# A change to a kernel

A Trainium2 kernel in raw Bass. Each change is traced through the code before it is run; then its result is given, and at the end why.

## The inputs

From the reference program:

~~~python
D_MODEL = 1024
BATCH = 1
SEQ = 512
DEPTH = 2
N_META = 16
CHUNK = 128
EPS = 1e-6
SSD_HEADS = 16
SSD_HEAD_DIM = 64
SSD_INNER = SSD_HEADS * SSD_HEAD_DIM
SSD_GROUPS = 4
SSD_STATE = 128
SSD_CONV = 4
SSD_XBC = SSD_INNER + 2 * SSD_GROUPS * SSD_STATE
RET_HEADS = 4
RET_QK_DIM = 256
RET_V_DIM = 256
RET_QK_WIDTH = RET_HEADS * RET_QK_DIM
RET_WIDTH = RET_HEADS * RET_V_DIM
SB_HEADS = 16
SB_HEAD_DIM = 64
SB_WIDTH = SB_HEADS * SB_HEAD_DIM
LRU_WIDTH = 1024
LRU_BLOCKS = 8
LRU_BLOCK = LRU_WIDTH // LRU_BLOCKS
LRU_CONV = 4
LRU_C = 8.0
FFN_DIM = 2816
FFN_CONV = 3
MIX0_IN = SSD_INNER + SSD_XBC + SSD_HEADS + 2 * RET_QK_WIDTH + 2 * RET_WIDTH
MIX0_OUT = SSD_INNER + RET_WIDTH
MIX1_IN = 3 * SB_WIDTH + 2 * LRU_WIDTH
MIX1_OUT = SB_WIDTH + LRU_WIDTH
kernel_name = 'hybrid_ssd_retention_stickbreak_rglru_block'
~~~

The reference program's inputs, by name, type and shape:

~~~text
x: float32 [1, 512, 1024]
meta_tokens: float32 [16, 1024]
l0_mix_norm: float32 [1024]
l0_w_in: float32 [1024, 7184]
l0_ssd_conv_w: float32 [4, 2048]
l0_ssd_conv_b: float32 [2048]
l0_ssd_dt_bias: float32 [16]
l0_ssd_a_log: float32 [16]
l0_ssd_d: float32 [16]
l0_ssd_norm: float32 [1024]
l0_ret_norm: float32 [1024]
l0_w_out: float32 [2048, 1024]
l0_ffn_norm: float32 [1024]
l0_ffn_w_in: float32 [1024, 5632]
l0_ffn_conv_w: float32 [3, 5632]
l0_ffn_conv_b: float32 [5632]
l0_ffn_w_out: float32 [2816, 1024]
l1_mix_norm: float32 [1024]
l1_w_in: float32 [1024, 5120]
l1_lru_conv_w: float32 [4, 1024]
l1_lru_conv_b: float32 [1024]
l1_lru_wa: float32 [8, 128, 128]
l1_lru_ba: float32 [1024]
l1_lru_wx: float32 [8, 128, 128]
l1_lru_bx: float32 [1024]
l1_lru_lambda: float32 [1024]
l1_w_out: float32 [2048, 1024]
l1_ffn_norm: float32 [1024]
l1_ffn_w_in: float32 [1024, 5632]
l1_ffn_conv_w: float32 [3, 5632]
l1_ffn_conv_b: float32 [5632]
l1_ffn_w_out: float32 [2816, 1024]
final_norm: float32 [1024]
~~~

## The kernel

This version passes the check below. Parts that the changes do not touch are left out, as marked.

~~~python
import concourse.bass as bass
from concourse import mybir
from contextlib import ExitStack
P = 128
D_MODEL, SEQ, N_META = 1024, 512, 16
T = SEQ + N_META
H2 = T // 2
FROM_MIX1, FROM_CONV1, FROM_OUT = 12, 14, N_META
KD = D_MODEL // P
EPS = 1e-6
SSD_HEADS, SSD_GROUPS, HEAD = 16, 4, 64
HPG = SSD_HEADS // SSD_GROUPS
RET_HEADS = 4
SB_SCALE = HEAD ** -0.5
# ... lines 15 to 19 left out
NT = 5
SZ = [P, P, P, P, T - 4 * P]
WJ = [T - P * j for j in range(NT)]
OFF = [sum(WJ[:j]) for j in range(NT)]
CAUSAL = sum(WJ)
FULL = OFF[4]
PIECES = [(0, 0, 512, 0, 0, 0), (0, 512, 16, 1, 0, 512), (1, 128, 400, 1, 16, 528),
          (2, 256, 272, 2, 0, 928), (3, 384, 144, 2, 272, 1200), (4, 512, 16, 2, 416, 1344)]
BANKS = [(0, 512, 0), (1, 416, 512), (2, 416, 928)]
RET_PIECES = [(0, 0, 288, 0, 0, 0), (0, 288, 240, 1, 0, 288), (1, 128, 400, 2, 0, 528),
# ... lines 30 to 41 stand in the diff
                  ("ssd_cw", 64), ("ssd_cb", 16), ("ssd_norm", 8), ("ret_norm", 8),
                  ("f0_cw", 3 * 2 * KF), ("f0_cb", 2 * KF), ("f1_cw", 3 * 2 * KF), ("f1_cb", 2 * KF),
                  ("lru_cw", 32), ("lru_cb", 8), ("lru_ba", 8), ("lru_bx", 8), ("lru_lam", 8),
                  ("ssd_d", 16), ("ssd_dtb", 1), ("ssd_alog", 1)]:
    COLS[_name] = _n
    _n += _k
NCOL = _n
NORMS = ("mix0", "ffn0", "mix1", "ffn1", "final")
# ... lines 50 to 65 left out
class Chain:
    def __init__(self, eng, sem):
        self.eng, self.sem, self.base, self.n = eng, sem, 0, 0
    def link(self, ins):
        ins.then_inc(self.sem, 1)
        self.n += 1
        self.eng.wait_ge(self.sem, self.base + self.n)
# ... lines 73 to 78 left out
def build(nc, x_h, vec_h, cst_h, dec_h, w_dt, w_ssd, w_ret, w_out0, w_fi0, w_fo0, w_l1, w_out1, w_fi1, w_fo1,
# ... lines 80 to 83 left out
    with ctx:
        def sb(name, shape, dt=f32, where=ctx):
            return where.enter_context(nc.sbuf_tensor(name, shape, dt))
        def sem(name):
            return ctx.enter_context(nc.semaphore(name))
        hT = sb("hT", [P, KD, T])
        hn_hi = sb("hn_hi", [P, KD, T], f32r)
        hn_lo = sb("hn_lo", [P, KD, T], f32r)
        raw = [sb(f"raw{s}", [P, KH * P]) for s in range(2)]
        whi = [sb(f"whi{s}", [P, KH * P], f32r) for s in range(2)]
        wlo = [sb(f"wlo{s}", [P, KH * P], f32r) for s in range(2)]
        vec = sb("vec", [P, NCOL])
# ... lines 96 to 102 stand in the diff
        acc = sb("acc", [P, T])
        rstd = sb("rstd", [P, T])
        eps_col = sb("eps_col", [P, 1])
        hb = sb("hb", [P, 2, 8])
        nsp, nspt = sb("nsp", [P, 8]), sb("nspt", [P, 8])
        frs = sb("frs", [P, 4])
        idle_g, idle_v, idle_a = (sb(n, [P, 6]) for n in ("idle_g", "idle_v", "idle_a"))
        def scope():
            return ExitStack()
        with scope() as mix:
# ... lines 113 to 117 left out
            with scope() as s1:
# ... lines 119 to 124 left out
                cbs = sb("cbs", [P, CAUSAL], f32, s1)
                dec = [sb(f"dec{s}", [P, CAUSAL], f32, s1) for s in range(HPG)]
# ... lines 127 to 132 left out
            with scope() as s2:
# ... lines 134 to 137 left out
                sdec = sb("sdec", [P, CAUSAL], f32, s2)
# ... lines 139 to 143 left out
            with scope() as s3:
                qs = [sb(f"qs{s}", [P, T], f32, s3) for s in range(2)]
                ks = [sb(f"ks{s}", [P, T], f32, s3) for s in range(2)]
                q_turned, k_turned = (sb(n, [P, T], f32, s3) for n in ("q_turned", "k_turned"))
                vs, gt, xc, tr = vr[:, 0, :], vr[:, 1, :], gr[:, 0, :], gr[:, 1, :]
                ubx = ub[:, 0, :]
                gw = [sb(f"gw{s}", [P, 2 * P], f32, s3) for s in range(2)]
                sv_tok = [sb(f"sv_tok{s}", [P, NT, P], f32, s3) for s in range(2)]
                lbuf = sb("lbuf", [P, CAUSAL], f32, s3)
                spb = sb("spb", [P, CAUSAL], f32, s3)
                sp_hi = sb("sp_hi", [P, CAUSAL], f32r, s3)
                sp_lo = sb("sp_lo", [P, CAUSAL], f32r, s3)
                later = sb("later", [P, LATER], f32, s3)
                spare = slice(KD * P, KH * P)
                later_hi = (whi[0][:, spare], sb("later_hi", [P, 416], f32r, s3)[:], whi[1][:, spare])
                later_lo = (wlo[0][:, spare], sb("later_lo", [P, 416], f32r, s3)[:], wlo[1][:, spare])
                wts = [sb(f"wts{s}", [P, CAUSAL], f32, s3) for s in range(2)]
# ... lines 161 to 173 left out
        sp_ = ctx.enter_context(nc.psum_tensor("small", [P, 4, 512], f32))
# ... lines 175 to 217 left out
        z_done, l_done, spf_done, suf_done, wb_done, w_done, pv_done = (
            sem(n) for n in ("z_done", "l_done", "spf_done", "suf_done", "wb_done", "w_done", "pv_done"))
# ... lines 220 to 224 left out
        prep_done, spl_done, spl_ln, zero_done = sem("prep_done"), sem("spl_done"), sem("spl_ln"), sem("zero_done")
        block = ctx.enter_context(nc.Block())
        @block.sync
        def _(sp):
# ... lines 229 to 253 left out
            def turn_heads(i, b):
                if isinstance(i, int) and i == 0:
                    sp.wait_ge(zero_done, 1)
                for c, src, dst in ((0, qs[b % 2], q_turned), (1, ks[b % 2], k_turned)):
# ... lines 258 to 260 left out
                    for e in range(2):
                        sp.dma_start(dst[HEAD * (1 - e):HEAD * (2 - e), :],
                                     src[HEAD * e:HEAD * (e + 1), :]).then_inc(turned_in, 16)
# ... lines 264 to 290 left out
            for c in range(KD):
                sp.wait_ge(final_done, c + 1)
                sp.dma_start(out[:, c, :], yT[:, c, N_META:T]).then_inc(out_done, 16)
            sp.wait_ge(out_done, 16 * KD)
        @block.tensor
        def _(pe):
            def gemm(w, t, rhs_hi, rhs_lo, k0=0, kt=KD, first=True, last=True, ready=None, after=None, t0=0,
# ... lines 298 to 304 left out
                for k in range(kt):
                    if ready is not None:
                        pe.wait_ge(ready[0], ready[1] + k0 + k + 1)
                    cols = slice(k * P, (k + 1) * P)
                    for n, (wp, rp) in enumerate(((whi, rhs_hi), (whi, rhs_lo), (wlo, rhs_hi))):
                        for h, q0, width in pieces:
                            ins = pe.matmul(psum[:, h, 0:width], wp[w.par][:, cols], rp[:, k0 + k, q0:q0 + width],
                                            start=first and k == 0 and n == 0,
                                            stop=last and k == kt - 1 and n == 2)
# ... lines 314 to 328 left out
            def to_tokens(src, bank0, done):
                for i in range(NT):
                    for c in range(2):
                        ins = pe.transpose(sp_[0:SZ[i], bank0 + i // 2, (i % 2) * 256 + c * P:(i % 2) * 256 + (c + 1) * P],
                                           src[:, c, P * i:P * i + SZ[i]], ident)
                ins.then_inc(done, 1)
            def causal(keys, queries, done, pieces):
                for j, q0, n, b, c0, _ in pieces:
                    for d, (kk, qq) in enumerate(zip(keys, queries)):
                        ins = pe.matmul(sp_[0:SZ[j], b, c0:c0 + n], kk[:, P * j:P * j + SZ[j]], qq[:, q0:q0 + n],
# ... lines 339 to 345 left out
            for c in range(6):
                hgemm(At(6, 0, W_SSD + c), At(6, 0, T_SSD + c), after=norm_first if c == 0 else None)
                if c == 2:
                    pe.wait_ge(cs_done, 1)
                    for n, src in enumerate((dtx, csr)):
                        for i in range(NT):
                            ins = pe.transpose(sp_[0:SZ[i], 2, 80 * n + 16 * i:80 * n + 16 * i + 16],
                                               src[:, P * i:P * i + SZ[i]], ident[0:16, 0:16])
                    ins.then_inc(dtT_done, 1)
            pe.wait_ge(dtok_done, 1)
            def ssd_small(g, step):
# ... lines 357 to 360 left out
                if step == 1:
                    pe.wait_ge(xdt_done, g + 1)
                    causal([xcv[:, 2, :]], [xcv[:, 3, :]], cb_done, PIECES)
                if step in (3, 4):
                    ssd_values(g, step - 3)
            def ssd_values(g, c):
                pe.wait_ge(m_done, HPG * g + 2 * c + 2)
                for j in range(NT):
                    for q0, n, b in SSD_OUT[c]:
                        at, skip = max(q0, P * j), max(P * j - q0, 0)
                        if skip >= n:
                            continue
                        for e in range(2):
                            rows = slice(HEAD * e, HEAD * (e + 1))
                            ins = pe.matmul(sp_[rows, b, skip:n], x_dt[0:SZ[j], j, P * c + HEAD * e:P * c + HEAD * (e + 1)],
                                            dec[2 * c + e][0:SZ[j], OFF[j] + at - P * j:OFF[j] + q0 + n - P * j],
                                            start=j == 0, stop=P * (j + 1) >= min(q0 + n, T), skip_group_check=True)
# ... lines 378 to 385 left out
            def ssd_stage(g):
                for c in range(6):
                    later = c == 0 and not (isinstance(g, int) and g < 2)
                    hgemm(At(6, g, W_SSD + c), At(6, g, T_SSD + c), after=ssd_back(g - 2) if later else None)
# ... lines 390 to 393 left out
            def ret_values(c):
                for j in range(NT):
                    for q0, n, b in MIXED[c]:
                        at, skip = max(q0, P * j), max(P * j - q0, 0)
                        if skip < n:
                            ins = pe.matmul(sp_[:, b, skip:n], v_tok[0:SZ[j], j, c * P:(c + 1) * P],
                                            sdec[0:SZ[j], OFF[j] + at - P * j:OFF[j] + q0 + n - P * j], start=j == 0,
                                            stop=P * (j + 1) >= min(q0 + n, T), skip_group_check=True)
# ... lines 402 to 436 left out
            def project(wb, tb, rhs_hi, rhs_lo, kt, ready, per=2, t0=0):
                def tile(i, s, first_pair):
                    for kh in range(per):
                        gemm(At(2 * per, i, wb + per * s + kh), At(2, i, tb + s), rhs_hi, rhs_lo, k0=kh * kt, kt=kt,
                             first=kh == 0, last=kh == per - 1, ready=ready if first_pair and s == 0 else None,
# ... lines 442 to 449 left out
                    hgemm(At(2, 0, wb + s), At(2, 0, tb + s), ready=(nlo_done, KD * n) if s == 0 else None,
                          after=norm_behind(n) if s == 0 else None, t0=t0)
                with pe.Fori(1, KF) as i:
                    for s in range(2):
                        hgemm(At(2, i, wb + s), At(2, i, tb + s), t0=t0)
            project(W_OUT0 + KD, T_OUT0 + KD, y_hi, y_lo, KD, (ylo_done, KD), per=1)
            ffn_in(W_FI0, T_FI0, 1)
            project(W_FO0, T_FO0, hid_hi, hid_lo, KH, (hlo_done, 0))
# ... lines 458 to 476 stand in the diff
                if e == 0:
                    pe.wait_ge(svtok_done, n + 1)
                for k, (bk, c0, w, at) in enumerate(OWN_BANKS):
                    pe.wait_ge(sphi_done, 3 * head + k + 1)
                    pe.matmul(sp_[:, bk, c0:c0 + w], neg_r[:, 0, :], sp_hi[:, at:at + w], start=False, stop=True,
                              skip_group_check=True)
                pe.wait_ge(spf_done, head + 1)
                for bk, c0, w, at in OWN_BANKS:
                    pe.matmul(sp_[:, bk, c0:c0 + w], neg_r[:, 0, :], sp_lo[:, at:at + w], start=False, stop=True,
                              skip_group_check=True)
                pe.wait_ge(lathi_done, 3 * head + 3)
                for bk, c0, w, _, part in LATER_BANKS:
                    pe.matmul(sp_[:, bk, c0:c0 + w], neg_r[:, 1, :], later_hi[part][:, 0:w], start=False, stop=True,
                              skip_group_check=True)
                pe.wait_ge(latlo_done, 3 * head + 3)
                for bk, c0, w, _, part in LATER_BANKS:
                    ins = pe.matmul(sp_[:, bk, c0:c0 + w], neg_r[:, 1, :], later_lo[part][:, 0:w], start=False,
                                    stop=True, skip_group_check=True)
                ins.then_inc(suf_done, 1)
            def head_rows(e):
                return slice(HEAD * e, HEAD * (e + 1))
            def values_first(n, b):
# ... lines 499 to 513 stand in the diff
                wait_count(pe, w_done, n)
                pe.wait_ge(xc_done, n + 1)
                pe.wait_ge(gw_in[b], 16 * (half_n + 1))
                for gate, pieces in enumerate(GATE_PIECES):
                    for t0, w, bk, c0 in pieces:
                        ins = pe.matmul(sp_[:, bk, c0:c0 + w], gw[b][:, gate * P:(gate + 1) * P], xc[:, t0:t0 + w],
                                        start=True, stop=True, skip_group_check=True)
                ins.then_inc(gates_done, 1)
            def v_out(n):
                wait_count(pe, ysb_done, n - 1)
# ... lines 524 to 530 stand in the diff
                n = 2 * i + b
                before = not (isinstance(n, int) and n == 0)
                if (unit, k) == (0, 3) and before:
                    suffix(n - 1, 1)
                if (unit, k) == (1, 2):
                    gates(n, b, i)
                if (unit, k) == (1, 5):
                    pe.wait_ge(tri_done, n + 1)
# ... lines 539 to 578 left out
            def token_sums(src, first=False, last=False):
                for i in range(4):
                    at = N_META + P * i
                    ins = pe.matmul(sp_[:, 0, i:i + 1], src[:, at:at + P], ones[:, 0:1], start=first and i == 0,
                                    stop=last, skip_group_check=True)
                if last:
# ... lines 585 to 588 left out
            token_sums(sq[:, 1, :], last=True)
            pe.wait_ge(finv_done, 1)
            for i in range(4):
                ins = pe.matmul(sp_[:, 1, P * i:P * (i + 1)], frs[:, i:i + 1].to_broadcast([P, P]), ident, start=True,
# ... lines 593 to 595 left out
        def _(act):
            ch = Chain(act, a_seq)
            def split_hi(w, kt=KD):
                act.wait_ge(raw_in[w.par], 16 * (w.half + 1))
                wait_count(act, unit_done, w.v - 1)
                act.activation(whi[w.par][:, 0:kt * P], raw[w.par][:, 0:kt * P], ACT.Copy).then_inc(hi_done, 1)
                act.wait_ge(hi_done, w.v + 1)
            def gained(n, m):
                act.activation(hn_hi[:, m, :], hT[:, m, :], ACT.Copy, scale=pcol(NORMS[n], m)).then_inc(nhi_done, 1)
# ... lines 605 to 607 left out
            def root(n):
                act.wait_ge(ssq_done, n + 1)
                act.activation(halves(rstd[:]), sp_[:, 0:2, 0:H2], ACT.Sqrt, scale=1.0 / D_MODEL,
                               bias=eps_col[:, 0:1]).then_inc(root_done, 1)
            act.dma_start(vec[:], vec_h).then_inc(vec_in, 16)
            act.dma_start(cst[:], cst_h[:, 0:5 * P]).then_inc(const_in, 16)
# ... lines 614 to 627 left out
            act.activation(aexp[:], pcol("ssd_alog", rows=16), ACT.Exp).then_inc(aexp_done, 1)
            split_hi(At(6, 0, W_SSD + 2))
            ch.link(act.activation(nspt[:], pcol("lru_lam", 0, 8), ACT.Abs))
            act.wait_ge(dtx_done, 1)
            ch.link(act.activation(dtl, dtx, ACT.Abs))
            act.activation(nspt[:], nspt[:], ACT.Exp, scale=-1.0)
            ch.link(act.activation(dtl, dtl, ACT.Exp, scale=-1.0))
            act.activation(dtl, dtl, ACT.Ln, bias=1.0).then_inc(dtl_done, 1)
            act.activation(nspt[:], nspt[:], ACT.Ln, bias=1.0).then_inc(spl_ln, 1)
# ... lines 637 to 648 left out
            def ssd_small(g, step):
# ... lines 650 to 655 left out
                if step == 2:
                    act.wait_ge(cb_done, g + 1)
                    for b, n, at in BANKS:
                        act.activation(cbs[:, at:at + n], sp_[:, b, 0:n], ACT.Copy)
                    act.activation(cbs[0:SZ[4], FULL:CAUSAL], sp_[0:SZ[4], 2, 416:432], ACT.Copy).then_inc(cbs_done, 1)
# ... lines 661 to 667 left out
                if step == 6:
                    act.wait_ge(ysums_done, g + 1)
                    for h in range(2):
                        ins = act.activation(acc[:, h * H2:(h + 1) * H2], sp_[:, 3 * (1 - h), 0:H2], ACT.Ln,
                                             scale=1.0 / 256, bias=eps_col[:, 0:1])
                    ins.then_inc(yln_done, 1)
                if step == 7:
                    act.wait_ge(yln_done, g + 1)
                    act.activation(acc[:], acc[:], ACT.Exp, scale=-0.5).then_inc(yrs_done, 1)
            def decay(g, h):
                act.wait_ge(arg_done, HPG * g + h + 1)
                e = dec[h]
                act.activation(e[:, 0:FULL], e[:, 0:FULL], ACT.Exp)
                act.activation(e[0:SZ[4], FULL:CAUSAL], e[0:SZ[4], FULL:CAUSAL], ACT.Exp).then_inc(e_done, 1)
# ... lines 682 to 713 left out
            def ret_small(r, step):
                if step == 5:
                    wait_count(act, osum_done, r)
                    for c in range(2):
                        act.wait_ge(o_done, 2 * r + c + 1)
                        for q0, n, b in MIXED[c]:
                            ins = act.activation(osq[:, c, q0:q0 + n], sp_[:, b, 0:n], ACT.Square)
                        ins.then_inc(osq_done, 1)
                    act.activation(idle_a[:, 2:3], eps_col[:], ACT.Ln)
                if step == 6:
                    act.wait_ge(osums_done, r + 1)
                    act.activation(halves(acc[:]), sp_[:, 0:2, 0:H2], ACT.Ln, scale=1.0 / 256,
                                   bias=eps_col[:, 0:1]).then_inc(oln_done, 1)
                    act.wait_ge(oln_done, r + 1)
                    act.activation(acc[:], acc[:], ACT.Exp, scale=-0.5).then_inc(ors_done, 1)
# ... lines 729 to 757 left out
            def y_early(L, wb):
                for k, y in enumerate(EARLY[L]):
# ... lines 760 to 763 left out
                    act.activation(hn_hi[:, k, :], yT[:, y, :], ACT.Copy).then_inc(yhi_done, 1)
                split_hi(At(0, 0, wb + 1))
            def y_late(L, tiles):
                for k in tiles:
                    act.activation(y_hi[:, k, :], yT[:, LATE[L][k], :], ACT.Copy).then_inc(yhi_done, 1)
# ... lines 769 to 776 left out
            def project(wb, tb, kt, n, per=2, following=True):
                def tile(i, s, m, last=False):
                    if per == 1 and not last:
                        split_hi(At(2, i, wb + s + 2))
                    if per == 2 and (following or not last):
                        split_hi(At(4, i, wb + 2 * s + 2), KD if last else kt)
                    if per == 2 and not last:
                        split_hi(At(4, i, wb + 2 * s + 3), kt)
                    if last and not following:
# ... lines 786 to 791 left out
                    else:
                        act.wait_ge(sq_done, KD * n + m + 1)
                        act.activation(hT[:, m, N_META:T], hT[:, m, N_META:T], ACT.Copy,
                                       scale=pcol(NORMS[n], m)).then_inc(fgain_done, 1)
# ... lines 796 to 801 left out
                tile(KD // 2 - 1, 1, KD - 1, last=True)
            def ffn_in(wb, tb, L):
                n = slice(FROM_CONV1 * L, T)
# ... lines 805 to 807 left out
                def hid(i):
                    act.wait_ge(hidf_done, KF * L + i)
                    act.activation(hid_hi[:, i - 1, n], hidf[:, n], ACT.Copy).then_inc(hhi_done, 1)
# ... lines 811 to 825 left out
            split_hi(At(0, 0, W_OUT0 + KD + 1))
            project(W_OUT0 + KD, T_OUT0 + KD, KD, 1, per=1)
            split_hi(At(2, 0, W_FI0 + 1))
            root(1)
            ffn_in(W_FI0, T_FI0, 0)
            project(W_FO0, T_FO0, KH, 2)
            split_hi(At(10, 0, W_L1 + 1))
            root(2)
# ... lines 834 to 855 stand in the diff
                    act.activation(later_hi[part][:, 0:w], later[:, at:at + w], ACT.Copy).then_inc(lathi_done, 1)
            def load_exp():
                act.activation(idle_a[:, 0:1], eps_col[:], ACT.Exp)
# ... lines 859 to 870 stand in the diff
                for gate, dst in enumerate((tr, ti)):
                    for t0, w, bk, c0 in GATE_PIECES[gate]:
                        ins = act.activation(dst[:, t0:t0 + w], sp_[:, bk, c0:c0 + w], ACT.Tanh, scale=0.5,
                                             bias=hb_col(gate, n))
                ins.then_inc(tri_done, 1)
                wait_count(act, ylru_done, n)
                act.wait_ge(tri_done, n + 1)
                act.activation(lt[:], tr, ACT.Tanh, scale=nsp_col(n), bias=nsp_col(n))
                act.activation(la, tr, ACT.Exp, scale=nsp_col(n), bias=nsp_col(n)).then_inc(la_done, 1)
                act.wait_ge(gu_done, n + 1)
                act.activation(ge, ge, ACT.Tanh, scale=GELU_C).then_inc(gth_done, 1)
            def l1_v(n, b):
                act.wait_ge(tvs_done, n + 1)
                wait_count(act, pv_done, n - 1)
                act.activation(sv_tok[b][:, 0:4, :], sp_[:, 3, :].rearrange("p (i c) -> p i c", c=P),
# ... lines 886 to 892 stand in the diff
                act.activation(yT[:, n, 0:N_META], sp_[:, 1, FIRST], ACT.Copy)
            def l1_heads_out(n):
                act.wait_ge(pv_done, n + 1)
                act.activation(yT[:, n, N_META:T], sp_[:, 3, :], ACT.Copy).then_inc(ysb_done, 1)
            def hb_col(gate, n):
                return hb[:, gate, bass.ds(n, 1)]
            def nsp_col(n):
                return nsp[:, bass.ds(n, 1)]
            for c in range(1, 5):
                split_hi(At(10, 0, W_L1 + c + 1))
            def lru_root(n):
                act.wait_ge(lb_done, n + 1)
                act.activation(lb[:], lb[:], ACT.Sqrt, scale=0.25).then_inc(root1_done, 1)
                load_exp()
            def l1_block(i, b, out=0, following=6, turn=None):
# ... lines 908 to 932 left out
                def last():
# ... lines 934 to 936 left out
                soft(n, 1, last)
# ... lines 938 to 964 left out
            act.activation(frs[:], sp_[:, 0, 0:4], ACT.Sqrt, scale=1.0 / D_MODEL,
                           bias=eps_col[:, 0:1]).then_inc(froot_done, 1)
        @block.vector
        def _(ve):
            ch = Chain(ve, v_seq)
            def split_lo(w, kt=KD):
                ve.wait_ge(hi_done, w.v + 1)
                n = slice(0, kt * P)
                ve.tensor_tensor(wlo[w.par][:, n], raw[w.par][:, n], whi[w.par][:, n].bitcast(f32),
                                 ALU.subtract).then_inc(lo_done, 1)
                ve.wait_ge(lo_done, w.v + 1)
            def gained(n, m):
                ve.wait_ge(nhi_done, KD * n + m + 1)
                ve.scalar_tensor_tensor(hn_lo[:, m, :], hT[:, m, :], pcol(NORMS[n], m), hn_hi[:, m, :].bitcast(f32),
                                        ALU.mult, ALU.subtract).then_inc(nlo_done, 1)
            def add_squares(n, m, s, first=False):
# ... lines 981 to 984 left out
                else:
                    ve.wait_ge(acc_done, KD * n + m)
                    ve.tensor_tensor(acc[:], acc[:], sq[:, s, :], ALU.add).then_inc(acc_done, 1)
# ... lines 988 to 991 left out
            def evacuate(w, t, dst, scale=None, t0=0):
                ve.wait_ge(unit_done, w.v + 1)
                if scale is None:
                    ins = ve.tensor_tensor(dst, gout(t.par, t0), halves(rstd[:], t0), ALU.mult)
                else:
                    ins = ve.scalar_tensor_tensor(dst, gout(t.par, t0), scale, halves(rstd[:], t0), ALU.mult, ALU.mult)
                ins.then_inc(pair_free[t.par], 1)
            def conv(dst, src, taps, w0, b0, link, done, t0=0):
                dst = dst[:, t0:T] if t0 else dst
                link(ve.tensor_scalar(dst, src[:, t0 + taps - 1:taps - 1 + T], w0(taps - 1), b0, ALU.mult, ALU.add))
                for k in range(taps - 2, -1, -1):
                    ins = ve.scalar_tensor_tensor(dst, src[:, t0 + k:k + T], w0(k), dst, ALU.mult, ALU.add)
                    if k:
                        link(ins)
# ... lines 1006 to 1014 left out
                gained(0, m)
                if m == 0:
                    split_lo(At(0, 0, 0))
            split_lo(At(0, 0, 1))
            for m in range(KD):
                add_squares(0, m, m % 2, first=m == 0)
            ve.wait_ge(const_in, 16)
# ... lines 1022 to 1031 stand in the diff
            ve.tensor_tensor(halves(dtx), sp_[0:16, 2:4, 0:H2], halves(rstd[0:16, :]),
                             ALU.mult).then_inc(dtx0_done, 1)
            ve.wait_ge(dtx0_done, 1)
            ve.tensor_scalar(dtx, dtx, pcol("ssd_dtb", rows=16), None, ALU.add).then_inc(dtx_done, 1)
            def ssd_tile(g, c):
                w, t = At(6, g, W_SSD + c), At(6, g, T_SSD + c)
                if c >= 4:
                    evacuate(w, t, halves(zc[:, c - 4, :]))
# ... lines 1040 to 1042 left out
            def ssd_conv(g, c):
# ... lines 1044 to 1050 left out
                conv(xcv[:, c, :], ub[:, c % 2, :], 4, lambda k: pcol("ssd_cw", 4 * ct + k), pcol("ssd_cb", ct),
                     ch.link, conv_done)
            def bc4(ap, n):
                return ap.unsqueeze(3).to_broadcast([n, ap.shape[1], HPG, HEAD])
            def heads(ap):
                return ap.rearrange("p i (h d) -> p i h d", h=HPG)
            def x_times_dt(g):
# ... lines 1058 to 1062 left out
                ve.tensor_tensor(heads(x_dt[0:SZ[4], 4:5, :]), heads(sp_[0:SZ[4], 3:4, 0:256]),
                                 bc4(dts[0:SZ[4], 4:5, :], SZ[4]), ALU.mult).then_inc(xdt_done, 1)
            def weigh_pair(g, c):
                for h in (2 * c, 2 * c + 1):
# ... lines 1067 to 1069 left out
                    ve.tensor_tensor(e[:, 0:FULL], e[:, 0:FULL], cbs[:, 0:FULL], ALU.mult)
                    ve.tensor_tensor(e[0:SZ[4], FULL:CAUSAL], e[0:SZ[4], FULL:CAUSAL], cbs[0:SZ[4], FULL:CAUSAL],
                                     ALU.mult).then_inc(m_done, 1)
            def take(g, c):
                ve.wait_ge(y_done, 2 * g + c + 1)
                skip = dcol[:, bass.ds(2 * g + c, 1)]
                for q0, n, b in SSD_OUT[c]:
                    ins = ve.scalar_tensor_tensor(yb[:, c, q0:q0 + n], xs[:, c, q0:q0 + n], skip, sp_[:, b, 0:n], ALU.mult,
                                                  ALU.add)
                ch.link(ins)
                ve.tensor_tensor(yb[:, c, :], yb[:, c, :], zc[:, c, :], ALU.mult).then_inc(yz_done, 1)
            def add_pair(g):
                ve.wait_ge(ysq_done, 2 * g + 2)
                ve.tensor_tensor(acc[:], xs[:, 0, :], xs[:, 1, :], ALU.add).then_inc(ysum_done, 1)
# ... lines 1084 to 1089 left out
            def args(g, h):
# ... lines 1091 to 1093 left out
                for j in range(NT):
                    ins = ve.tensor_scalar(dec[h][0:SZ[j], OFF[j]:OFF[j] + WJ[j]], cs_bc[0:SZ[j], h, P * j:T],
                                           ncs_tok[0:SZ[j], j, bass.ds(HPG * g + h, 1)], 0.0, ALU.add, ALU.min)
                ins.then_inc(arg_done, 1)
            for c in range(5):
                split_lo(At(6, 0, W_SSD + c + 2))
                ssd_tile(0, c)
                if c == 3:
                    ve.wait_ge(dtT_done, 1)
                    for n, (dst, sign) in enumerate(((dt_tok, 1.0), (ncs_tok, -1.0))):
                        ve.tensor_scalar(dst[:, 0:4, :], sp_[:, 2, 80 * n:80 * n + 64].rearrange("p (i h) -> p i h", h=16),
                                         sign, None, ALU.mult)
                        ins = ve.tensor_scalar(dst[0:SZ[4], 4, :], sp_[0:SZ[4], 2, 80 * n + 64:80 * n + 80], sign, None,
# ... lines 1107 to 1110 left out
                if c == 0:
                    ve.wait_ge(dtl_done, 1)
                    ch.link(ve.scalar_tensor_tensor(dtx, dtx, 0.0, dtl, ALU.max, ALU.add))
                    ve.wait_ge(aexp_done, 1)
                    ch.link(ve.tensor_scalar(dtl, dtx, aexp[:, 0:1], -1.0, ALU.mult, ALU.mult))
                    ve.tensor_tensor_scan(csr, one_row, dtl, 0.0, ALU.mult, ALU.add).then_inc(cs_done, 1)
                    for e in range(2):
                        rows = slice(HEAD * e, HEAD * (e + 1))
# ... lines 1119 to 1121 left out
                    ch.link(ve.tensor_scalar(nsp[:], pcol("lru_lam", 0, 8), -1.0, 0.0, ALU.mult, ALU.max))
                    ve.wait_ge(spl_ln, 1)
                    ch.link(ve.tensor_tensor(nsp[:], nsp[:], nspt[:], ALU.add))
# ... lines 1125 to 1183 left out
            def rotate(r, dst, src, last_tile, link):
# ... lines 1185 to 1189 left out
                link(ve.tensor_tensor(dst[:, 0, :], src[:, 0, :], cos, ALU.mult))
                link(ve.tensor_tensor(dst[:, 0, :], dst[:, 0, :], rt[:], ALU.subtract))
                ve.tensor_tensor(rt[:], src[:, 1, :], cos, ALU.mult)
                link(ve.tensor_tensor(dst[:, 1, :], src[:, 0, :], sin, ALU.mult))
                ve.tensor_tensor(dst[:, 1, :], dst[:, 1, :], rt[:], ALU.add).then_inc(rot_done, 1)
            def ret_small(r, step):
                if step == 1:
                    ve.wait_ge(tv_done, r + 1)
                    wait_count(ve, o_done, 2 * r)
                    v_in = [sp_[0:SZ[i], i // 2, (i % 2) * 256:(i % 2) * 256 + 256] for i in range(NT)]
                    for i in range(NT):
                        ins = ve.bn_stats(stats[0:SZ[i], i, :], v_in[i])
                    ch.link(ins)
                    ve.tensor_copy(idle_v[:, 0:1], eps_col[:])
                    for i in range(NT):
                        ins = ve.bn_aggr(mv[0:SZ[i], i, :], stats[0:SZ[i], i, :])
                    ch.link(ins)
                    ve.tensor_copy(idle_v[:, 1:2], eps_col[:])
                    for i in range(NT):
                        ins = ve.tensor_scalar(v_tok[0:SZ[i], i, :], v_in[i], mv[0:SZ[i], i, 0:1], None, ALU.subtract)
                    ins.then_inc(vtok_done, 1)
                if step == 3:
                    ve.wait_ge(sc_done, r + 1)
                    for j, q0, n, b, c0, at in RET_PIECES:
                        d0 = q0 - P * j
                        ins = ve.tensor_tensor(sdec[0:SZ[j], at:at + n], sp_[0:SZ[j], b, c0:c0 + n],
                                               rdec[0:SZ[j], r, d0:d0 + n], ALU.mult)
                    ins.then_inc(sdec_done, 1)
                if step == 5:
                    ve.wait_ge(gs_done, 2 * (r + 1))
                    for c in range(2):
                        ve.wait_ge(osq_done, 2 * r + c + 1)
                        gain = pcol("ret_norm", 2 * r + c)
                        for q0, n, b in MIXED[c]:
                            ins = ve.scalar_tensor_tensor(yT[:, 8 + 2 * r + c, q0:q0 + n], sp_[:, b, 0:n], gain,
                                                          gr[:, c, q0:q0 + n], ALU.mult, ALU.mult)
                        ins.then_inc(yg_done, 1)
                    ve.tensor_tensor(acc[:], osq[:, 0, :], osq[:, 1, :], ALU.add).then_inc(osum_done, 1)
# ... lines 1228 to 1234 left out
            def ret_stage(r):
                for c in range(8):
                    split_lo(At(8, r, W_RET + c + 1))
                    if c == 0:
                        ret_tile(r - 1, 7)
                        if isinstance(r, int) and r == 1:
                            rotate(0, rq, qr, 1, ch.link)
# ... lines 1242 to 1244 left out
                    if c == 1 and isinstance(r, int) and r == 1:
                        ve.wait_ge(rot_done, 1)
                        rotate(0, rk, kr, 3, ch.link)
                    if c == 4:
                        rotate(r, rq, qr, 1, ch.link)
                    if c == 6:
                        rotate(r, rk, kr, 3, ch.link)
# ... lines 1252 to 1263 left out
            def y_low(dst_hi, dst_lo, k, y, count):
                ve.wait_ge(yhi_done, count + k + 1)
                ve.tensor_tensor(dst_lo[:, k, :], yT[:, y, :], dst_hi[:, k, :].bitcast(f32),
                                 ALU.subtract).then_inc(ylo_done, 1)
            def y_early(L, between):
                for k, y in enumerate(EARLY[L]):
# ... lines 1270 to 1275 left out
            def add_tile(w, t, m, t0=0):
                ve.wait_ge(unit_done, w.v + 1)
                ve.tensor_tensor(halves(hT[:, m, :], t0), gout(t.par, t0), halves(hT[:, m, :], t0), ALU.add)\
# ... lines 1279 to 1288 left out
            def project(wb, tb, kt, n, per=2, following=True, t0=0):
                def tile(i, s, m, last=False):
                    if per == 1 and not last:
                        split_lo(At(2, i, wb + s + 2))
                    if per == 2 and (following or not last):
                        split_lo(At(4, i, wb + 2 * s + 2), KD if last else kt)
                    if per == 2 and not last:
                        split_lo(At(4, i, wb + 2 * s + 3), kt)
                    add_tile(At(2 * per, i, wb + per * s + per - 1), At(2, i, tb + s), m, t0)
                    if following or not last:
# ... lines 1299 to 1307 left out
                tile(KD // 2 - 1, 1, KD - 1, last=True)
            def ffn_in(wb, tb, L):
                t0 = FROM_MIX1 * L
                kept = slice(FROM_CONV1 * L, T)
                def f_conv(i, half, dst, done):
# ... lines 1313 to 1317 left out
                    conv(dst[:], ubf[half], 3, lambda k: pcol(f"f{L}_cw", 3 * ct + k), pcol(f"f{L}_cb", ct),
                         ch.link, done, t0=FROM_CONV1 * L)
# ... lines 1320 to 1324 left out
                def lo(i):
                    ve.wait_ge(hhi_done, KF * L + i)
                    ve.tensor_tensor(hid_lo[:, i - 1, kept], hidf[:, kept], hid_hi[:, i - 1, kept].bitcast(f32),
                                     ALU.subtract).then_inc(hlo_done, 1)
# ... lines 1329 to 1331 left out
                ch.link(ins)
# ... lines 1333 to 1351 left out
            split_lo(At(0, 0, W_OUT0 + KD + 1))
            project(W_OUT0 + KD, T_OUT0 + KD, KD, 1, per=1)
            split_lo(At(2, 0, W_FI0 + 1))
            invert(1)
            ffn_in(W_FI0, T_FI0, 0)
            project(W_FO0, T_FO0, KH, 2)
            split_lo(At(10, 0, W_L1 + 1))
            invert(2)
# ... lines 1360 to 1382 stand in the diff
                if between is not None:
                    between()
                for k, (_, _, w, at) in enumerate(OWN_BANKS):
                    ve.wait_ge(sphi_done, first + k + 1)
                    ins = ve.tensor_tensor(sp_lo[:, at:at + w], spb[:, at:at + w], sp_hi[:, at:at + w].bitcast(f32),
                                           ALU.subtract)
                ins.then_inc(spf_done, 1)
                for k, (_, _, w, at, part) in enumerate(LATER_BANKS):
                    ve.wait_ge(lathi_done, first + k + 1)
                    ve.tensor_tensor(later_lo[part][:, 0:w], later[:, at:at + w], later_hi[part][:, 0:w].bitcast(f32),
                                     ALU.subtract).then_inc(latlo_done, 1)
            def l1_tile(i, b, c):
# ... lines 1395 to 1402 left out
                dst = (qs[b % 2][:], ks[b % 2][:], vs, gt, ubx[:, 3:3 + T])[c]
                t0 = FROM_MIX1 if c in (0, 3) else 0
                evacuate(w, t, halves(dst, t0), SB_SCALE if c == 0 else None, t0=t0)
            def lru_in(i, b):
# ... lines 1407 to 1410 left out
                conv(xc, ubx, 4, lambda k: pcol("lru_cw", 4 * n + k), pcol("lru_cb", n), ch.link, xc_done)
            def gelu_in(n):
                wait_count(ve, ylru_done, n)
                ch.link(ve.tensor_tensor(ge, gt, gt, ALU.mult))
                ch.link(ve.tensor_scalar(ge, ge, 0.044715, 1.0, ALU.mult, ALU.add))
                ve.tensor_tensor(ge, ge, gt, ALU.mult).then_inc(gu_done, 1)
            def lru_var(n):
                ve.wait_ge(la_done, n + 1)
                ve.scalar_tensor_tensor(ti, ti, 1.0, xc, ALU.add, ALU.mult)
                ch.link(ve.tensor_scalar(lb[:], lt[:], -1.0, 1.0, ALU.mult, ALU.add))
                ch.link(ve.reciprocal(lb[:], lb[:]))
                ch.link(ve.scalar_tensor_tensor(lb[:], lt[:], -2.0, lb[:], ALU.mult, ALU.mult))
                ve.tensor_scalar(lb[:], lb[:], 0.0, None, ALU.max).then_inc(lb_done, 1)
            def gelu_out(n):
                ve.wait_ge(gth_done, n + 1)
                ch.link(ve.scalar_tensor_tensor(ge, ge, 1.0, gt, ALU.add, ALU.mult))
            def lru_out(n):
# ... lines 1428 to 1430 left out
                ch.link(ve.tensor_tensor_scan(acc[:], la, lb[:], 0.0, ALU.mult, ALU.add))
# ... lines 1432 to 1473 left out
            ve.wait_ge(zero_done, 1)
# ... lines 1475 to 1503 left out
            for m in range(KD):
                ve.tensor_tensor(yT[:, m, N_META:T], hT[:, m, N_META:T], sp_[:, 1, :], ALU.mult).then_inc(final_done, 1)
        @block.gpsimd
        def _(po):
            def await_count(sem_, n, k=0):
                po.wait_ge(sem_, n)
                po.tensor_tensor(idle_g[:, k:k + 1], eps_col[:], eps_col[:], ALU.mult)
            def mask(buf, done):
                for j in range(NT):
                    blk = buf[0:SZ[j], OFF[j]:OFF[j] + SZ[j]]
                    ins = po.affine_select(out=blk, in_=blk, compare_op=ALU.is_ge, fill=0.0, base=0,
                                           pattern=[[1, SZ[j]]], channel_multiplier=-1)
                ins.then_inc(done, 1)
            po.wait_ge(prep_done, 1)
            with po.Fori(0, SSD_GROUPS) as g:
                await_count(cbs_done, g + 1)
                mask(cbs, cbm_done)
            po.wait_ge(nlo_done, 3 * KD)
            for s in range(2):
                po.memset(qs[s][:, 0:FROM_MIX1], 0.0)
# ... lines 1524 to 1533 stand in the diff
    from concourse.bass_utils import run_bass_kernel_spmd as run
    a = {k: np.asarray(v) for k, v in inputs.items()}
    def units(w, cols, kts):
        res = []
        for c in cols:
            k0 = 0
            for kt in kts:
                blk = w[k0 * P:(k0 + kt) * P, c:c + P]
                res.append(blk.reshape(kt, P, P).transpose(1, 0, 2).reshape(P, kt * P))
                k0 += kt
# ... lines 1544 to 1570 left out
    cst_h = np.concatenate([np.eye(P, dtype=f), np.ones((P, P), f), -tri, -np.ones((P, P), f), -1e30 * tri, np.cos(ang),
# ... lines 1572 to 1578 left out
    z0, x0, b0, c0 = 0, 1024, 2048, 2560
    dt0, q0 = 3072, 3088
    ssd_cols = [c for g in range(SSD_GROUPS) for c in (x0 + 256 * g, x0 + 256 * g + P, b0 + P * g, c0 + P * g,
                                                       z0 + 256 * g, z0 + 256 * g + P)]
    ret_cols = [q0 + 1024 * n + 256 * r + P * d for r in range(RET_HEADS) for n in range(4) for d in range(2)]
# ... lines 1584 to 1597 left out
    named = {f"in_{n}": v for n, v in enumerate(arrays)}
# ... lines 1599 to 1604 left out
~~~

## The check

Each version is built for the chip and then run in the instruction-level simulator with its race detector on. The run must end, and the outputs must be finite and agree with the reference within bounds. A version can fail by a data race, a semaphore race, a deadlock, NaN or inf, wrong values, a read of memory that it has not written, or a refusal by the build. The simulator fills memory that was never written with NaN and refuses most reads of bytes that still belong to an earlier tile.

## Change 1, to the kernel above

~~~diff
--- before.py
+++ after.py
@@ -30,12 +30,19 @@
               (2, 256, 272, 1, 240, 928), (3, 384, 144, 0, 288, 1200), (4, 512, 16, 0, 432, 1344)]
 SSD_OUT = (((0, 256, 0), (256, 272, 3)), ((0, 256, 1), (256, 272, 2)))
 MIXED = (((0, 256, 0), (256, 272, 1)), ((0, 256, 2), (256, 272, 3)))
-V_LAST = ((1, 416), (2, 432))
+V_LAST = ((1, 400), (2, 448))
 FIRST = slice(480, 480 + 16)
 GATE_PIECES = (((0, 280, 0, 0), (280, 248, 1, 0)), ((0, 280, 2, 0), (280, 248, 1, 248)))
 LATER1, LATER2, LATER3, LATER = 528, 928, 1200, 1216
-OWN_BANKS = [(2, 0, 432, 928), (1, 0, 416, 512), (0, 0, 512, 0)]
-LATER_BANKS = [(2, P, 288, LATER2, 2), (1, 0, 416, 384, 1), (0, P, 384, 0, 0)]
+OWN_BANKS = [(2, 0, 448, 912), (1, 0, 400, 512), (0, 0, 512, 0)]
+LATER_BANKS = [(2, P, 288, LATER2, 2), (1, P, 272, LATER1, 0), (0, P - N_META, 400, 0, 1)]
+LAST_KEYS = T - P
+SB_PIECES = [(0, N_META, 512, 0, 0), (256, 256, 272, 2, 0), (384, 384, 144, 2, 272), (LAST_KEYS, 512, 16, 2, 416),
+             (0, 0, N_META, 2, 432), (128, 128, 400, 1, 0)]
+SB_BANKS = [(0, 512, 0), (1, 400, 512), (2, 448, 912)]
+SB_OFF = [0, 512, 912, 1184, 1328]
+SB_FIRST = slice(1344, 1344 + N_META)
+SB_ORDER = (0, 2, 1)
 COLS = {}
 _n = 0
 for _name, _k in [("mix0", KD), ("ffn0", KD), ("mix1", KD), ("ffn1", KD), ("final", KD),
@@ -96,7 +103,7 @@
         cst = sb("cst", [P, 5 * P])
         ident_b = sb("ident_b", [P, P], mybir.dt.bfloat16)
         never = sb("never", [P, P], mybir.dt.bfloat16)
-        never2 = sb("never2", [P, 432], mybir.dt.bfloat16)
+        never2 = sb("never2", [P, 448], mybir.dt.bfloat16)
         neg_r = sb("neg_r", [P, 2, P], f32r)
         ident, ones = cst[:, 0:P], cst[:, P:2 * P]
         sq = sb("sq", [P, 2, T])
@@ -458,19 +465,19 @@
             def scores(n, b, e, behind=None):
                 if e == 0:
                     pe.wait_ge(turned_in, 64 * (n + 1))
-                for j, q0, w, bk, c0, _ in PIECES:
+                for k0, q0, w, bk, c0 in SB_PIECES:
                     if e == 1 and c0 == 0:
-                        pe.wait_ge(wb_done, 3 * n + bk + 1)
-                    at = HEAD * (e if bk == 0 else 1 - e)
-                    kk, qq = (ks[b], qs[b]) if bk == 0 else (k_turned, q_turned)
-                    pe.matmul(sp_[0:SZ[j], bk, c0:c0 + w], kk[at:at + HEAD, P * j:P * j + SZ[j]],
+                        pe.wait_ge(wb_done, 3 * n + SB_ORDER.index(bk) + 1)
+                    at = HEAD * (e if bk < 2 else 1 - e)
+                    kk, qq = (ks[b], qs[b]) if bk < 2 else (k_turned, q_turned)
+                    pe.matmul(sp_[:, bk, c0:c0 + w], kk[at:at + HEAD, k0:k0 + P],
                               qq[at:at + HEAD, q0:q0 + w], start=c0 == 0, stop=True, skip_group_check=True)
                 if behind is not None:
                     behind()
-                for j, _, _, bk, c0, _ in (PIECES[0], PIECES[2]):
-                    pe.matmul(sp_[:, bk, c0:c0 + P], ident_b[:], never[:], start=False, stop=True,
-                              skip_group_check=True)
-                pe.matmul(sp_[:, 2, 0:432], ident_b[:], never2[:], start=False, stop=True,
+                pe.matmul(sp_[:, 0, 0:P - N_META], ident_b[:], never[:, N_META:P], start=False, stop=True,
+                          skip_group_check=True)
+                pe.matmul(sp_[:, 1, 0:P], ident_b[:], never[:], start=False, stop=True, skip_group_check=True)
+                pe.matmul(sp_[:, 2, 0:448], ident_b[:], never2[:], start=False, stop=True,
                           skip_group_check=True).then_inc(z_done, 1)
             def suffix(n, e):
                 head = 2 * n + e
@@ -499,15 +506,15 @@
                 pe.wait_ge(w_done, n + 1)
                 for e in range(2):
                     c = head_rows(e)
-                    pe.matmul(sp_[c, 1, FIRST], sv_tok[b][:, 0, c], wts[e][:, 0:N_META], start=False, stop=True,
+                    pe.matmul(sp_[c, 1, FIRST], sv_tok[b][:, 0, c], wts[e][:, SB_FIRST], start=False, stop=True,
                               skip_group_check=True)
             def values(n, b):
                 for j in range(NT):
                     q0 = max(N_META, P * j)
                     for e in range(2):
                         c = head_rows(e)
-                        ins = pe.matmul(sp_[c, 3, q0 - N_META:512], sv_tok[b][0:SZ[j], j, c],
-                                        wts[e][0:SZ[j], OFF[j] + q0 - P * j:OFF[j] + WJ[j]], start=j == 0,
+                        ins = pe.matmul(sp_[c, 3, q0 - N_META:512], sv_tok[b][:, j, c],
+                                        wts[e][:, SB_OFF[j]:SB_OFF[j] + T - q0], start=j == 0,
                                         stop=j == NT - 1, skip_group_check=True)
                 ins.then_inc(pv_done, 1)
             def gates(n, b, half_n):
@@ -524,7 +531,7 @@
                 for i in range(4):
                     pe.transpose(sp_[:, 3, P * i:P * (i + 1)], vs[:, P * i:P * (i + 1)], ident)
                 for e, (bk, c0) in enumerate(V_LAST):
-                    ins = pe.matmul(sp_[0:SZ[4], bk, c0:c0 + HEAD], vs[:, 512:T], ident[:, HEAD * e:HEAD * (e + 1)],
+                    ins = pe.matmul(sp_[:, bk, c0:c0 + HEAD], vs[:, LAST_KEYS:T], ident[:, HEAD * e:HEAD * (e + 1)],
                                     start=True, stop=True)
                 ins.then_inc(tvs_done, 1)
             def l1_small(i, b, unit, k):
@@ -834,22 +841,17 @@
             act.wait_ge(spl_done, 1)
             def soft(n, e, between, behind=None):
                 act.wait_ge(z_done, 2 * n + e + 1)
-                act.activation(lbuf[0:SZ[4], FULL:CAUSAL], sp_[0:SZ[4], 2, 416:432], ACT.Abs)
-                for b, w, at in reversed(BANKS):
+                for b, w, at in reversed(SB_BANKS):
                     ins = act.activation(lbuf[:, at:at + w], sp_[:, b, 0:w], ACT.Abs)
                 ch.link(ins)
-                act.activation(lbuf[0:SZ[4], FULL:CAUSAL], lbuf[0:SZ[4], FULL:CAUSAL], ACT.Exp, scale=-1.0)
-                ch.link(act.activation(lbuf[:, 0:FULL], lbuf[:, 0:FULL], ACT.Exp, scale=-1.0))
+                ch.link(act.activation(lbuf[:], lbuf[:], ACT.Exp, scale=-1.0))
                 between()
-                act.activation(lbuf[0:SZ[4], FULL:CAUSAL], lbuf[0:SZ[4], FULL:CAUSAL], ACT.Ln, bias=1.0)
-                for b, w, at in reversed(BANKS):
+                for b, w, at in reversed(SB_BANKS):
                     act.activation(lbuf[:, at:at + w], lbuf[:, at:at + w], ACT.Ln, bias=1.0).then_inc(l_done, 1)
                 if behind is not None:
                     behind()
-                for k, (b, w, at) in enumerate(reversed(BANKS)):
+                for k, (b, w, at) in enumerate(reversed(SB_BANKS)):
                     act.wait_ge(sum_done, 3 * (2 * n + e) + k + 1)
-                    if b == 2:
-                        act.activation(sp_hi[0:SZ[4], FULL:CAUSAL], spb[0:SZ[4], FULL:CAUSAL], ACT.Copy)
                     act.activation(sp_hi[:, at:at + w], spb[:, at:at + w], ACT.Copy).then_inc(sphi_done, 1)
                 act.wait_ge(later_done, 2 * n + e + 1)
                 for _, _, w, at, part in LATER_BANKS:
@@ -859,12 +861,13 @@
             def weigh(n, e):
                 act.wait_ge(suf_done, 2 * n + e + 1)
                 wait_count(act, pv_done, n)
-                for b, w, at in BANKS:
+                for k in SB_ORDER:
+                    b, w, at = SB_BANKS[k]
                     ins = act.activation(wts[e][:, at:at + w], sp_[:, b, 0:w], ACT.Exp)
-                    if e == 0 and b < 2:
+                    if e == 0:
                         ins.then_inc(wb_done, 1)
-                ins = act.activation(wts[e][0:SZ[4], FULL:CAUSAL], sp_[0:SZ[4], 2, 416:432], ACT.Exp)
-                ins.then_inc(wb_done if e == 0 else w_done, 1)
+                if e == 1:
+                    ins.then_inc(w_done, 1)
             def l1_gates(n):
                 act.wait_ge(gates_done, n + 1)
                 wait_count(act, lm_done, n)
@@ -886,7 +889,7 @@
                                ACT.Copy).then_inc(svmain_done, 1)
             def l1_v_last(n, b):
                 for e, (bk, c0) in enumerate(V_LAST):
-                    ins = act.activation(sv_tok[b][0:SZ[4], 4, HEAD * e:HEAD * (e + 1)], sp_[0:SZ[4], bk, c0:c0 + HEAD],
+                    ins = act.activation(sv_tok[b][:, 4, HEAD * e:HEAD * (e + 1)], sp_[:, bk, c0:c0 + HEAD],
                                          ACT.Copy)
                 ins.then_inc(svtok_done, 1)
             def l1_first_out(n):
@@ -1022,10 +1025,12 @@
             ve.tensor_copy(ident_b[:], ident)
             ve.tensor_copy(never[:], cst[:, 4 * P:5 * P])
             ch.link(ve.memset(never2[:], 0.0))
-            for j, _, _, bk, c0, _ in PIECES:
-                if bk == 2:
-                    ve.tensor_copy(never2[0:SZ[j], c0:c0 + SZ[j]], cst[0:SZ[j], 4 * P:4 * P + SZ[j]])
-            ve.tensor_copy(neg_r[:], cst[:, 2 * P:4 * P].rearrange("p (a c) -> p a c", a=2))
+            for at in (0, 272):
+                ve.tensor_copy(never2[:, at:at + P], cst[:, 4 * P:5 * P])
+            last = slice(5 * P - N_META, 5 * P)
+            ve.tensor_scalar(never2[:, 416:432], cst[:, last], cst[:, 5 * P - N_META:5 * P - N_META + 1], -1e30,
+                             ALU.subtract, ALU.add)
+            ve.tensor_copy(never2[:, 432:448], cst[:, 4 * P:4 * P + N_META])
             split_lo(At(6, 0, W_SSD + 1))
             invert(0)
             ve.wait_ge(unit_done, 1)
@@ -1360,23 +1365,21 @@
             def soft(n, e, between=None):
                 first = 3 * (2 * n + e)
                 def add(k):
-                    b, w, at = BANKS[2 - k]
+                    b, w, at = SB_BANKS[2 - k]
                     ve.scalar_tensor_tensor(spb[:, at:at + w], sp_[:, b, 0:w], 0.0, lbuf[:, at:at + w], ALU.max,
                                             ALU.add).then_inc(sum_done, 1)
                 ve.wait_ge(l_done, first + 1)
-                ve.scalar_tensor_tensor(spb[0:SZ[4], FULL:CAUSAL], sp_[0:SZ[4], 2, 416:432], 0.0,
-                                        lbuf[0:SZ[4], FULL:CAUSAL], ALU.max, ALU.add)
                 add(0)
                 ve.wait_ge(sum_done, first + 1)
-                ch.link(ve.tensor_copy(later[:, LATER3:LATER], spb[:, FULL:CAUSAL]))
-                ch.link(ve.tensor_tensor(later[:, LATER2:LATER2 + WJ[3]], spb[:, OFF[3]:OFF[3] + WJ[3]],
+                ch.link(ve.tensor_copy(later[:, LATER3:LATER], spb[:, SB_OFF[4]:SB_OFF[4] + WJ[4]]))
+                ch.link(ve.tensor_tensor(later[:, LATER2:LATER2 + WJ[3]], spb[:, SB_OFF[3]:SB_OFF[3] + WJ[3]],
                                          later[:, LATER3 - P:LATER], ALU.add))
-                ch.link(ve.tensor_tensor(later[:, LATER1:LATER1 + WJ[2]], spb[:, OFF[2]:OFF[2] + WJ[2]],
+                ch.link(ve.tensor_tensor(later[:, LATER1:LATER1 + WJ[2]], spb[:, SB_OFF[2]:SB_OFF[2] + WJ[2]],
                                          later[:, LATER2 - P:LATER2 + WJ[3]], ALU.add))
                 ve.wait_ge(l_done, first + 2)
                 add(1)
                 ve.wait_ge(sum_done, first + 2)
-                ve.tensor_tensor(later[:, 0:WJ[1]], spb[:, OFF[1]:OFF[1] + WJ[1]],
+                ve.tensor_tensor(later[:, 0:WJ[1]], spb[:, SB_OFF[1]:SB_OFF[1] + WJ[1]],
                                  later[:, LATER1 - P:LATER1 + WJ[2]], ALU.add).then_inc(later_done, 1)
                 ve.wait_ge(l_done, first + 3)
                 add(2)
@@ -1524,10 +1527,8 @@
             po.memset(gt[:, 0:FROM_MIX1], 0.0)
             po.memset(ubx[:, 0:3], 0.0)
             for gap in (slice(WJ[1], LATER1), slice(LATER1 + WJ[2], LATER2), slice(LATER2 + WJ[3], LATER3)):
-                po.memset(later[:, gap], 0.0)
-            po.memset(spb[:, FULL:CAUSAL], 0.0)
-            po.memset(sp_lo[:, FULL:CAUSAL].bitcast(f32), 0.0)
-            po.memset(sp_hi[:, FULL:CAUSAL].bitcast(f32), 0.0).then_inc(zero_done, 1)
+                ins = po.memset(later[:, gap], 0.0)
+            ins.then_inc(zero_done, 1)
 def kernel(**inputs):
     import numpy as np
     import concourse.bacc as bacc
~~~

### Trace

1. Hunks, in the diff's order.
- Constants: `V_LAST`, `OWN_BANKS`, `LATER_BANKS` change. `SB_PIECES`, `SB_BANKS`, `SB_OFF`, `SB_FIRST` and `SB_ORDER` are new.
- `never2` grows from 432 to 448 columns.
- `scores`: 128 key rows everywhere, banks 0 and 1 direct, bank 2 turned, new `wb_done` targets, new mask widths.
- `values_first`, `values`, `v_out`: new `wts` offsets, 128 rows for the last key block.
- Scalar `soft`, `weigh`, `l1_v_last`: the 16-row tails go.
- Vector start-up: masks in `never2` are rebuilt, and the copy into `neg_r` is in the removed lines.
- Vector `soft`: offsets from `SB_OFF`.
- GpSimd: memsets of `spb`, `sp_lo`, `sp_hi` go, and `zero_done` moves.

2. Layout. T = 528, WJ = 528, 400, 272, 144, 16. Bank 0 holds keys 0..127 with queries 16..527 (512 columns). Bank 1 holds keys 128..255 with queries 128..527 (400). Bank 2 holds 272 + 144 + 16 + 16 = 448. In SBUF the starts are 0, 512, 912, and 912 + 448 = 1360 = CAUSAL. Blocks 2, 3 and 4 begin at 912, 1184 and 1328, and the first queries at 1344. These match `SB_OFF` and `SB_FIRST`. Every bank stays within 512 fp32 columns.

3. Does the last block count keys 400..511 twice? Its rows are keys 400..527, so rows 0..111 must be masked. The line computes `(x - s) + -1e30` with s from column 112 of the `-1e30 * tri` block. PSUM holds z and `suffix` adds `neg_r[:, 0, :]`, which is −tri. The log weight needs minus the softplus sum over keys at or after the row, so tri includes its diagonal. For row p < 112: x = 0 and s = 0, giving −1e30. For p ≥ 112: s = −1e30, so x = 0 gives 0 and x = −1e30 gives −1e30. The mask is right, and masked softplus is max(−1e30, 0) + ln(1 + 0) = 0. The pointer scalar with an immediate has the same form as `aexp[:, 0:1], -1.0`.

4. Other masks. Bank 0 starts at query 16, and `never[:, N_META:P]` covers 112 columns. Bank 1 takes all of `never`. `never2` has triangles at 0 and 272, and 432:448 takes triangle columns 0..15. The memset, linked first, fills 128..271 and 400..415. All 448 columns are written.

5. Later sums. `later` at 1200:1216 takes block 4. 928:1072 is block 3 plus 1072:1216, whose first 128 columns are a zeroed gap. 528:800 is block 2 plus 800:1072. 0:400 is block 1 plus 400:800. The banks: bank 2 columns 128..415 take 928..1215, bank 1 columns 128..399 take 528..799, and bank 0 columns 112..511 take 0..399. Part 1 needs 400 of 416 columns. Part 0 needs 272, less than the 384 it took before. The lengths close.

6. Semaphores. `weigh` with e = 0 increments `wb_done` three times, for banks 0, 2, 1. `scores` with e = 1 waits 3n+1 for bank 0, 3n+2 for bank 2 and 3n+3 for bank 1. At n = 0 these are 1, 2, 3, and at n = 7 they are 22, 23, 24. `sum_done` and `sphi_done` still get three per head in the order 2, 1, 0. `w_done` gets one per pair on the last `Exp`. Scalar's queue is strict FIFO by the Trainium skill's TensorE page, and the increment sits on the last of its reads.

7. Do the wider `v_out` matmuls clear an open group? The output now spans four quadrants, and the Trainium skill's PSUM page says a `first_mm` clears the whole bank on each quadrant written. Quadrant 0 was already cleared in this way. The calls that place `v_out` are left out, so quadrants 1 to 3 cannot be followed line by line. An interleaving with an open score group would already have broken quadrant 0. Columns 400:464 and 448:512 avoid scores and `FIRST` at 480:496.

8. Values. At j = 4, q0 = 512, `wts` 1328:1344 meets `sv_tok[b][:, 4, c]`, written for all 128 rows by `l1_v_last` from `vs[:, 400:528]`. Row 112 is key 512 in both. At j = 0 the width is 512, and at j = 2 it is 272. Good.

9. Removed memsets. `spb`, `sp_hi` and `sp_lo` at 1344:1360 are now written on all partitions through bank 2's 448-wide operations. `zero_done` still gets one increment, after the other memsets in Pool order. No unwritten tail remains there.

10. Removed writer. The before side has `ve.tensor_copy(neg_r[:], cst[:, 2 * P:4 * P].rearrange("p (a c) -> p a c", a=2))`. It sits in the removed lines, and none of the six added lines writes `neg_r`. Could the hunk merely show it as moved? The header is `-1022,10 +1025,12`: six context lines plus four removed, then six context lines plus six added. The six added are the loop, its copy, `last`, the two-line `tensor_scalar` and the copy to 432:448. No other hunk adds a `neg_r` write either. No second writer is visible in the printed lines, and a full copy here would make one redundant.

11. Consequence. `neg_r = sb("neg_r", [P, 2, P], f32r)` is allocated in the outer context and holds its own bytes for the whole kernel. Its readers remain: `pe.matmul(sp_[:, bk, c0:c0 + w], neg_r[:, 0, :], sp_hi[...], start=False ...)`, then the `sp_lo` and `neg_r[:, 1, :]` forms. At n = 0, e = 0, the first one runs on bank 2 once `sphi_done` reaches 1. The stationary operand is the simulator's NaN fill. NaN times any softplus is NaN, even times zero, so all 448 columns of bank 2 become NaN on every partition. `weigh` exponentiates them into `wts[0]`, and `values` spreads them into `yT`. No semaphore depends on the data, so nothing hangs first.

12. Weighing. Layout, masks, later sums and counts close, and the quadrant question of step 7 is only a possibility. The missing `neg_r` copy is certain on every schedule. Its root is memory never written. The simulator fills such bytes with NaN rather than refusing them, and no earlier tensor owned them, so the visible failure should be NaN at the first suffix matmul. A report as an unwritten read is the near alternative. The forecast is NaN in layer 1's stick-breaking heads.

Verdict before the run: it produces NaN or inf (chance of passing: 3 in 100).

### Result

The version read memory that it had not written, or went out of bounds.

~~~text
RuntimeError: Attempt to read data for sbuf tensor neg_r (id: 20) accessed memory that's uninitialized
~~~

## Trying a fix

Steps 10 and 11 found this fault: the change removed the only visible copy into `neg_r`, and the suffix matmuls still read it. The message names that tensor, `neg_r` (id: 20), and reports the uninitialized read itself, the near alternative of step 12. The repair restores the copy in the Vector start-up.

~~~diff
--- before.py
+++ after.py
@@ -1032,4 +1032,5 @@
                              ALU.subtract, ALU.add)
             ve.tensor_copy(never2[:, 432:448], cst[:, 4 * P:4 * P + N_META])
+            ve.tensor_copy(neg_r[:], cst[:, 2 * P:4 * P].rearrange("p (a c) -> p a c", a=2))
             split_lo(At(6, 0, W_SSD + 1))
             invert(0)
~~~

The copy stands where it stood before, after `const_in` and ahead of the later Vector work, so both halves of `neg_r` are written long before layer 1 reads them. It adds no semaphore count and no space. What remains is a second fault that the first one hid: the wider `v_out` outputs at columns 400:464 and 448:512, the new `wb_done` order, or the mask from a pointer scalar. The trace closes the counts and layout, so a pass is more likely than not. Chance of passing: 77 in 100.

The patched version passed the check.

The pass confirms that the missing copy was the only fault the check met, and that the rest of the change passes with it; no hunk was tested alone, and the patched version was not run on a chip. The patch cures the fault: it supplies the operand, adds no wait or semaphore increment, and gives up no part of the change.

## Why change 1 failed

The rule comes from the message: a plain matmul's read of uninitialized SBUF is refused. Allocation gives a tensor bytes but no contents, so a writer is needed before its first reader. Before the change, the start-up `tensor_copy` protected these lines.

A chip would be harmed too, though this was not run: `suffix` would multiply `sp_hi`, `sp_lo`, `later_hi` and `later_lo` by whatever bytes SBUF held.

The trace in hindsight. The forecast had the right cause but the wrong manner of failure. Step 10 decided it, with its recount of the hunk header as 6 + 4 and 6 + 6 lines.

Steps 11 and 12 did not hold on how it shows. Step 11 says "The stationary operand is the simulator's NaN fill". Step 12 says "The simulator fills such bytes with NaN rather than refusing them". The run refused the read, so no NaN was reported. Step 12 did keep this report as the near alternative.

Step 7 rested on left-out calls of `v_out`. The patched version keeps the wider matmuls and passes, so in the simulator they raised no failure with the masks, offsets and counts as changed.

To carry over. When a hunk replaces a block of writes, list every tensor the removed lines wrote and find its new writer before its first remaining reader. Here a reader without a writer was reported as an uninitialized read, before any NaN result.
